# A change to a kernel

A Trainium2 kernel in raw Bass. Each change is traced through the code before it is run; then its result is given, and at the end why.

## The inputs

From the reference program:

~~~python
D_MODEL = 1024
BATCH = 1
SEQ = 256
DEPTH = 2
GRID_W = 64
N_BRANCH = 4
BRANCH_W = 256
HEAD_DIM = 64
ATT_HEADS = 4
ATT_KV_HEADS = 2
ATT_BLOCK = 128
ROPE_THETA = 10000.0
QK_EPS = 1e-6
RW_HEADS = 4
RW_DECAY_LORA = 64
RW_A_LORA = 64
RW_G_LORA = 128
RW_GN_EPS = 64e-5
RW_SIZES = (BRANCH_W, BRANCH_W, BRANCH_W, RW_DECAY_LORA, RW_DECAY_LORA, RW_A_LORA, RW_G_LORA)
RW_COLS = sum(RW_SIZES)
S5_GROUP = 16
S5_GROUPS = BRANCH_W // S5_GROUP
S5_STATE = 64
ML_HEADS = 4
ML_CHUNK = 64
ML_CONV_W = 5
IN_SIZES = (ATT_HEADS * HEAD_DIM, ATT_KV_HEADS * HEAD_DIM, ATT_KV_HEADS * HEAD_DIM, RW_COLS, BRANCH_W,
            2 * BRANCH_W, BRANCH_W, 2 * ML_HEADS, 2 * ML_HEADS, BRANCH_W)
IN_COLS = sum(IN_SIZES)
D_FF = 2816
N_EXPERTS = 8
TOP_K = 2
D_FF_EXPERT = 3584
N_DENSE = (DEPTH + 1) // 2
N_MOE = DEPTH // 2
ALPHA = (2 * DEPTH) ** 0.25
BETA = (8 * DEPTH) ** -0.25
LN_EPS = 1e-5
kernel_name = 'hybrid_gated_parallel_encoder'
~~~

The reference program's inputs, by name, type and shape:

~~~text
x: float32 [1, 256, 1024]
w_in: float32 [2, 1024, 2896]
b_in: float32 [2, 2896]
att_gq: float32 [2, 64]
att_gk: float32 [2, 64]
rw_mix: float32 [2, 2, 1088]
rw_w0: float32 [2, 2, 256]
rw_w2: float32 [2, 2, 64, 256]
rw_a0: float32 [2, 256]
rw_a2: float32 [2, 64, 256]
rw_g2: float32 [2, 128, 256]
rw_kk: float32 [2, 256]
rw_ka: float32 [2, 256]
rw_rk: float32 [2, 4, 64]
rw_ln_g: float32 [2, 256]
rw_ln_b: float32 [2, 256]
s5_lam_re: float32 [2, 2, 16, 64]
s5_lam_im: float32 [2, 2, 16, 64]
s5_log_dt: float32 [2, 2, 16]
s5_b_re: float32 [2, 16, 64, 16]
s5_b_im: float32 [2, 16, 64, 16]
s5_c_re: float32 [2, 2, 16, 16, 64]
s5_c_im: float32 [2, 2, 16, 16, 64]
s5_d: float32 [2, 256]
s5_glu_w: float32 [2, 256, 256]
s5_glu_b: float32 [2, 256]
ml_conv_w: float32 [2, 5, 512]
ml_conv_b: float32 [2, 512]
ml_ib: float32 [2, 2, 4]
ml_fb: float32 [2, 2, 4]
w_gate: float32 [2, 4, 1024, 1024]
b_gate: float32 [2, 4, 1024]
w_branch: float32 [2, 4, 256, 1024]
w_out: float32 [2, 1024, 1024]
ln1_g: float32 [2, 1024]
ln1_b: float32 [2, 1024]
ffn_w1: float32 [1, 1024, 2816]
ffn_w3: float32 [1, 1024, 2816]
ffn_w2: float32 [1, 2816, 1024]
moe_router: float32 [1, 1024, 8]
moe_w1: float32 [1, 8, 1024, 3584]
moe_w3: float32 [1, 8, 1024, 3584]
moe_w2: float32 [1, 8, 3584, 1024]
ln2_g: float32 [2, 1024]
ln2_b: float32 [2, 1024]
~~~

## The kernel

This version passes the check below. Parts that the changes do not touch are left out, as marked.

~~~python
from contextlib import ExitStack
import numpy as np
import concourse.bass as bass
from concourse import mybir
from concourse.alu_op_type import AluOpType as ALU
F32 = mybir.dt.float32
I32 = mybir.dt.int32
U32 = mybir.dt.uint32
ACT = mybir.ActivationFunctionType
AX = mybir.AxisListType.X
P = 128
T = 256
TT = T // P
D = 1024
# ... lines 15 to 18 left out
HD = 64
CH = 64
NCH = T // CH
# ... lines 22 to 26 left out
CAP = 88
# ... lines 28 to 45 left out
PV = {}
# ... lines 47 to 90 left out
        for lev in range(6):
# ... lines 92 to 114 left out
def encoder(nc, A):
    with ExitStack() as ctx:
        def sb(name, shape, dt=F32):
            return ctx.enter_context(nc.sbuf_tensor(name, shape, dt))
        def sem(name):
            return ctx.enter_context(nc.semaphore(name))
        banks = [ctx.enter_context(nc.psum_tensor(f"bank{i}", [P, 512], F32)) for i in range(8)]
        RB = 6
        ring = sb("ring", [P, RING, UNIT])
        x_tok = sb("x_tok", [P, TT, D])
# ... lines 125 to 150 left out
        def V(name, k=0, n=1):
            at, _ = PV[name]
# ... lines 153 to 156 left out
        ident = C("ident")
        EPS6, EPSG, EPSL, HALFPI = (C("eps", k, 1) for k in range(4))
        S = {n: sem(n) for n in (
            "bank_filled", "act_freed", "dve_freed", "act_step", "dve_step", "pool_step", "x_loaded", "ident_loaded", "cst_loaded", "pv_loaded", "pm_loaded", "pv2_loaded", "pm2_loaded",
            "lnp_loaded", "ln_cols_loaded", "xT_ready", "xT_ready_dve", "p_ready", "pads_zeroed", "unit_used", "stored",
            "at_qg", "at_sq", "at_rs", "at_qr", "at_v", "at_max", "at_exp", "at_p", "at_pT", "at_done",
            "rw_params", "rw_scaled", "rw_shift", "rw_th", "rw_tg", "rw_sg", "rw_ta", "rw_tw", "rw_gate", "rw_kk",
            "rw_sq", "rw_ss", "rw_bonus", "rw_V", "rw_cum", "rw_exp", "rw_feat", "rw_tok", "rw_M", "rw_CT", "rw_P",
# ... lines 165 to 178 left out
        issued = {}
        def inc(ins, name):
            issued[name] = issued.get(name, 0) + 1
            return ins.then_inc(S[name], 1)
        def stepper(eng, own):
            def step(ins, name=None, hold=True):
                name = name or own
                inc(ins, name)
                if hold:
                    eng.wait_ge(S[name], issued[name])
# ... lines 189 to 193 left out
        def add_unit(key, src, shape):
# ... lines 195 to 197 left out
            dst = slot(u)[:, 0:n].rearrange(f"p ({' '.join(names)}) -> p {' '.join(names)}",
                                            **dict(zip(names, shape)))
            units[key] = u
            stream.append((key, src, dst))
        first_ff = {}
        for L in range(DEPTH):
            for k, (j, n) in enumerate(IN_UNITS):
                add_unit(("in", L, k), A["w_in"][L, j:j + n].rearrange("n p c -> p n c"), (n, D))
            for br, k in MERGE_UNITS:
                if k < 4:
                    add_unit(("gate", L, br, k),
                             A["w_gate"][L, 8 * br + 2 * k:8 * br + 2 * k + 2].rearrange("n p c -> p n c"), (2, D))
                else:
                    add_unit(("branch", L, br), A["w_branch"][L, br], (2, D))
# ... lines 212 to 216 left out
                    add_unit(("ff", s), A["ffn"][s].unsqueeze(1), (1, UNIT))
        def slot_uses(u):
            return u // RING + 1
        def unit_wait(pe, key):
            u = units[key]
# ... lines 222 to 227 stand in the diff
        at_qg, at_sq, at_rs = area(0, 3, T), area(768, 3, T), area(1536, 3, T)
        at_t, at_qr = area(2304, 3, T), area(3072, 3, T)
        at_v = area(3840, TT, P)
        at_p, at_pT = area(4096, 4, TT, T), area(6144, 4, TT, T)
        rw_sh = area(0, 9, T)
        rw_a, rw_gate, rw_kk, rw_kp = (area(2304 + 512 * k, 2, T) for k in range(4))
        rw_cin, rw_cex = area(4352, 4, T), area(5376, 4, T)
        rw_AR = area(6400, 4, NCH, 2, CH)
        rw_BT, rw_KT = area(8448, 4, T), area(9472, 4, T)
        rw_tot, rw_etot = area(10496, 4, NCH), area(10512, 4, NCH)
        rw_Bt, rw_Kt, rw_Vt = area(10528, 4, NCH, HD), area(11552, 4, NCH, HD), area(12576, 2, NCH, HD)
        rw_MM = area(13088, 4, NCH, 4, CH)
        rw_X, rw_XT = area(17184, 16, CH), area(18208, 16, CH)
        rw_P = rw_cin.rearrange("p a b -> p (a b)").rearrange("p (m c) -> p m c", m=16)
        rw_CT = rw_cex.rearrange("p a b -> p (a b)").rearrange("p (m c) -> p m c", m=16)
        rw_S2 = area(4352, 2, 4, HD)
        rw_Z, rw_U, rw_T = area(4864, 4, HD), area(5120, 4, HD), area(5376, 4, HD)
        rw_Y = area(8448, 2, T)
# ... lines 246 to 267 left out
        merged = x_tok.rearrange("p a d -> p (a d)").rearrange("p (k t) -> p k t", k=KT)
        gate_old = proj[:, 0:14, :].rearrange("p a b -> p (a b)")[:, 0:7 * 512].rearrange("p (c n) -> p c n", c=7)
        def gate_chunk(br, k):
            if br == 2:
                return merged[:, 2 * k:2 * k + 2, :].rearrange("p a b -> p (a b)")
            if br == 1:
# ... lines 274 to 276 left out
            if br:
                return gate_old[:, k + 2, :]
            return gate_old[:, 6, :] if k == 2 else brT[:, 2, :, :].rearrange("p a b -> p (a b)")
        def gates_done(L, br, k):
            return 16 * L + GATES.index((br, k)) + 1
        def sums_done(L, br, k):
            return 16 * L + 4 * BRANCHES.index(br) + k + 1
        extra = [area(UNIT * k, UNIT) for k in range(EX_RING - RING)]
        ln_gb = area(9216, 2, D)
        ln_bs, ln_mv, ln_rstd = area(11264, TT, 2, 6), area(11288, TT, 2), area(11292, TT)
# ... lines 287 to 295 left out
        nine = [area(16676 + 20 * k, TT, NE + 2) for k in range(3)]
        rank9, choice9, weight9 = (a[:, :, 0:NE + 1] for a in nine)
        def resid(doubled):
            return C("resid", P * doubled, P)
        XT_READY = ("xT_ready", "xT_ready_dve")
# ... lines 301 to 308 stand in the diff
        BLOCKS = EX_STEPS // EX_RING
        HIDDEN_BANK, HIDDEN_LAST = (0, 1, 0, 1, 0, 1, 4), (3, 3, 2, 2, 2, 2, 7)
        ACTIVE_H = ff_h.rearrange("p a b -> p (a b)")[:, 0:EX_RING * CAP].rearrange("p (a b) -> p a b", a=EX_RING)
        ex_slot, ex_loaded = [], []
        for m in range(EX_RING):
            if m < len(extra):
                ex_slot.append(extra[m])
                ex_loaded.append((extra_loaded[m], 0))
            else:
                u = first_ff[1] + m - len(extra)
                ex_slot.append(slot(u))
# ... lines 320 to 335 stand in the diff
            def transposed_x(call, ready):
                b = []
                for tt in range(TT):
                    ready(tt)
                    for g in range(4):
                        if tt == 0:
                            b.append(open_bank(("xT", call, g), XT_READY[g % 2]))
                        for k in range(2):
                            last = nc.tensor.transpose(b[g][:, k * T + tt * P:k * T + (tt + 1) * P],
                                                       x_tok[:, tt, (2 * g + k) * P:(2 * g + k + 1) * P], ident)
                        if tt == TT - 1:
                            fill(last)
            def residual(bank, tt, hf, doubled):
                for q in range(4):
                    last = mm(bank[:, q * P:(q + 1) * P], xT[:, 4 * hf + q, tt * P:(tt + 1) * P], resid(doubled),
                              start=(q == 0), stop=False, skip_group_check=True)
                return last
            def project(L):
                j = 0
                for k, (j0, n) in enumerate(IN_UNITS):
                    w = unit_wait(pe, ("in", L, k))
                    for i in range(n):
# ... lines 358 to 367 left out
                        if i == n - 1:
                            if not bank_full:
                                inc(last, "unit_used")
                            unit_ends(("in", L, k), "bank_filled" if bank_full else "unit_used")
                        if bank_full and j // 2 == S5_BU_AT:
                            s5_inputs(L)
                        if bank_full and j // 2 in S5_READ_AT:
                            s5_read(L, S5_READ_AT[j // 2])
# ... lines 376 to 393 left out
            def attention(L):
# ... lines 395 to 403 left out
                for n in range(4):
                    pe.wait_ge(S["at_p"], 4 * L + n + 1)
                    b = open_bank(("pT", L, n), "at_pT")
                    for st in range(2):
                        for tt in range(TT):
                            last = nc.tensor.transpose(b[:, st * T + tt * P:st * T + (tt + 1) * P],
                                                       at_p[:, n, tt, st * P:(st + 1) * P], ident)
# ... lines 411 to 422 left out
            def rwkv(L):
# ... lines 424 to 436 left out
                for q in range(2):
                    b = open_bank(("rwV", L, q), "rw_V")
                    for ch in range(NCH):
                        for h in (0, 64):
                            last = mm(b[h:h + 64, ch * 64:(ch + 1) * 64], rw_sh[h:h + 64, 4 + q, ch * CH:(ch + 1) * CH],
                                      ident[h:h + 64, h:h + 64], start=True, stop=True)
# ... lines 443 to 450 left out
                fill(last)
                gate(L, 0, 0)
                pe.wait_ge(S["rw_bonus"], L + 1)
                b = open_bank(("rwb", L), "dve_freed")
                fill(mm(b[:, :], C("sum64"), rw_bonus_in(), start=True, stop=True))
# ... lines 456 to 469 stand in the diff
                        for c in range(2):
                            ch = 2 * cp + c
                            for k, src in enumerate((rw_BT, rw_KT)):
                                for h in (0, 64):
                                    last = mm(b[h:h + 64, (2 * c + k) * P:(2 * c + k + 1) * P],
                                              src[h:h + 64, dp, ch * CH:(ch + 1) * CH],
                                              rw_AR[h:h + 64, dp, ch, :, :].rearrange("p a b -> p (a b)"),
# ... lines 477 to 482 stand in the diff
                        ml_rows(L)
                    for d in range(2):
                        n = 12 * L + 2 * lev + d
                        pe.wait_ge(S["rw_CT"], n + 1)
                        if lev:
                            pe.wait_ge(S["rw_X"], 10 * L + 2 * (lev - 1) + d + 1)
                        b = open_bank(("rwP", L, lev, d), "rw_P" if lev else "rw_X")
                        for m in range(8):
                            for h in (0, 64):
                                x = rw_X[h:h + 64, 8 * d + m, :] if lev else ident[h:h + 64, h:h + 64]
# ... lines 493 to 495 left out
                    for d in range(2):
                        if lev == 0:
                            continue
                        n = 12 * L + 2 * lev + d
                        pe.wait_ge(S["rw_P"], n - 2 * L - 1)
                        pe.wait_ge(S["rw_XT"], n - 1)
                        if lev < 5:
                            b = open_bank(("rwQ", L, lev, d), "rw_X")
                            for m in range(8):
                                for h in (0, 64):
# ... lines 506 to 512 stand in the diff
                                          rw_XT[h:h + 64, 8 * d + m, :], start=True, stop=True)
# ... lines 514 to 552 stand in the diff
                b = open_bank(("rwmu", L), "dve_freed")
                fill(mm(b[:, :], C("mean64"), rw_Y.rearrange("p a b -> p (a b)"), start=True, stop=True))
            def rwkv_variance(L):
                pe.wait_ge(S["rw_ysq"], L + 1)
                b = open_bank(("rwvar", L), "act_freed")
                fill(mm(b[:, :], C("mean64"), rw_q.rearrange("p a b -> p (a b)"), start=True, stop=True))
# ... lines 559 to 562 left out
            def s5_inputs(L):
                pe.wait_ge(S[("pm_loaded", "pm2_loaded")[L]], 16)
                pe.wait_ge(S["p_ready"], 12 * L + 1)
                for i in range(S5T):
                    h = 32 * (i % 4)
                    b = open_bank(("bu", L, i), "s5_bu")
                    for k, name in enumerate(("bre", "bim")):
# ... lines 570 to 572 left out
            def s5_read(L, n):
# ... lines 574 to 578 left out
                for k in range(4):
                    for i in range(4):
                        col = (0, 1, 2, 2)[k]
                        last = mm(banks[6 + half][32 * i:32 * i + 32, 0:T],
                                  s5_cc[:, col, (d * S5T + half * 4 + i) * 32:(d * S5T + half * 4 + i + 1) * 32],
                                  s5_pr[k][:, i, :], start=(d == 0 and k == 0), stop=(d == 1 and k == 3),
                                  skip_group_check=True)
# ... lines 586 to 608 left out
            def mlstm(L):
# ... lines 610 to 617 left out
                def scores(h):
# ... lines 619 to 625 left out
                    for d in range(2):
                        r = 4 * d + h
                        last = mm(two(b)[:, d, :], ident[0:8, r:r + 1].to_broadcast([8, P]), ml_row[4 + d][0:8, :],
# ... lines 629 to 654 left out
                for ct in range(2):
                    for tt in range(TT):
                        last = nc.tensor.transpose(b[:, ct * T + tt * P:ct * T + (tt + 1) * P],
                                                   ml_h[:, tt, ct * P:(ct + 1) * P], ident)
                fill(last)
            def gate(L, br, k):
                w = unit_wait(pe, ("gate", L, br, k))
                b = open_bank(("gate", L, br, k), "mg_gate")
# ... lines 663 to 667 left out
                unit_ends(("gate", L, br, k), "bank_filled")
            def branch(L, br, quarters):
                w = unit_wait(pe, ("branch", L, br))
                done, n = BRANCH_DONE[br]
                pe.wait_ge(S[done], n * (L + 1))
                for k in quarters:
                    b = open_bank(("br", L, br, k), "mg_sum")
                    for q in range(2):
# ... lines 676 to 682 stand in the diff
                for k in range(4):
                    residual(b[k], k // 2, k % 2, True)
                pe.wait_ge(S["mg_done"], 4 * (L + 1))
                for u in range(4):
                    w = unit_wait(pe, ("out", L, u))
                    order = [(c, k) for c in range(2) for k in range(4)]
                    if u == 3:
                        order = [(c, k) for k in range(4) for c in range(2)]
                    for c, k in order:
                        kt = 2 * u + c
                        last = mm(b[k][:, :], merged[:, kt, (k // 2) * P:(k // 2 + 1) * P],
                                  w[:, c, (k % 2) * 512:(k % 2 + 1) * 512], start=False, stop=(kt == KT - 1),
                                  skip_group_check=True)
# ... lines 696 to 699 left out
                    unit_ends(("out", L, u), "unit_used" if u < 3 else "bank_filled")
            def all_banks_free():
                for n in range(max(0, len(jobs) - RB), len(jobs)):
                    pe.wait_ge(S[jobs[n][0]], jobs[n][1])
# ... lines 704 to 711 left out
            def dense():
# ... lines 713 to 716 left out
                used_before["dense"] = issued["unit_used"]
                def hidden(s, i, first=True):
# ... lines 719 to 721 left out
                    h_products(ring[:, i, :], banks[i % 2], None if i or not first else 1)
                def down(s, i, last_step=False):
                    pe.wait_ge(S["h_ready"], s + 1)
                    for k in range(4):
                        last = mm(banks[2 + k][:, :], ff_h[:, i, (k // 2) * P:(k // 2 + 1) * P],
                                  ring[:, i, 2 * D + (k % 2) * 512:2 * D + (k % 2 + 1) * 512],
                                  start=False, stop=last_step, skip_group_check=True)
# ... lines 729 to 762 left out
            def experts():
                all_banks_free()
                for k in range(4):
                    residual(banks[4 + k], k // 2, k % 2, False).then_inc(S["z_filled"], 1)
# ... lines 767 to 785 left out
                def block(it, at):
# ... lines 787 to 793 left out
                    def down(s):
                        pe.wait_ge(S["h_ready"], steps + (h0 + s + 1))
                        for dt in range(KT):
                            for c in range(0, P, STRIP):
                                o = 2 * D + dt * P + c
                                last = mm(banks[2 + dt // 4][c:c + STRIP, dt % 4 * CAP:(dt % 4 + 1) * CAP],
                                          ex_slot[s][:, o:o + STRIP], ACTIVE_H[:, s, :],
                                          start=(s == 0 and dt % 4 == 0), stop=(s == EX_RING - 1),
                                          skip_group_check=True)
# ... lines 803 to 845 left out
                total = lambda k: mm(banks[FINAL_BANK[k]][:, :], ident, z_sum[:, k // 2, (k % 2) * 512:(k % 2 + 1) * 512],
                                     start=True, stop=False, skip_group_check=True)
# ... lines 848 to 850 left out
                turn_y(banks[0], 0, yT[:, 1, :, :], range(0, 4)).then_inc(S["yT_turned"], 1)
                turn_y(banks[1], 0, yT[:, 1, :, :], range(4, 8)).then_inc(S["yT_turned"], 1)
                total(3)
                pe.wait_ge(S["wT_ready"], passes * NE + 1)
                for hf in range(2):
                    pe.wait_ge(S[("ys_lo", "ys_hi")[hf]], 1)
                    for tt in range(TT):
                        last = mm(banks[FINAL_BANK[2 * tt + hf]][:, :], selwT[0:CAP, tt * P:(tt + 1) * P],
                                  ys[0:CAP, hf * 512:(hf + 1) * 512], start=False, stop=True, skip_group_check=True)
                last.then_inc(S["sc_filled"], 1)
            def gather(bank, at, cols):
                for tt in range(TT):
                    for c in range(0, P, STRIP):
                        last = mm(bank[c:c + STRIP, at:at + CAP], cols(tt, c), sel[:, tt, :], start=(tt == 0),
                                  stop=(tt == 1), skip_group_check=True)
                return last
            def strips(w, rhs, bank):
                for g in range(2):
                    for kt in range(KT):
                        for c in range(0, P, STRIP):
                            at = (g * KT + kt) * P + c
                            last = mm(bank[c:c + STRIP, g * CAP:(g + 1) * CAP], w[:, at:at + STRIP], rhs[:, kt, :],
                                      start=(kt == 0), stop=(kt == KT - 1), skip_group_check=True)
# ... lines 874 to 876 left out
            for L in range(DEPTH):
# ... lines 878 to 887 left out
                if L == 0:
                    dense()
                    assert len(jobs) % RB == 0
                    transposed_x(2, lambda tt: pe.wait_ge(S["ln_z2"], 2 * tt + 2))
                else:
# ... lines 893 to 901 stand in the diff
            return a.rearrange("p a b -> p (a b)")
        @block.scalar
        def _(act):
            step = stepper(act, "act_step")
            f = nc.scalar.activation
            def read_xT(call):
                for g in (0, 2):
                    b = bank_of(act, ("xT", call, g))
                    if call == 0:
                        ins = nc.scalar.copy(xT[:, 2 * g:2 * g + 2, :], two(b))
# ... lines 912 to 916 left out
                    step(ins, "xT_ready", hold=False)
            def gate(L, br, k):
                b = bank_of(act, ("gate", L, br, k))
                act.wait_ge(S["rw_params"], L + 1)
                if br == 3 and k < 2:
                    act.wait_ge(S["mg_sum"], sums_done(L, 0, k))
                for q in range(2):
                    ins = f(gate_chunk(br, k)[:, q * T:(q + 1) * T], two(b)[:, q, :], ACT.Tanh, scale=0.5,
                            bias=small[:, 64 + 8 * br + 2 * k + q:65 + 8 * br + 2 * k + q])
                step(ins, "mg_gate", hold=False)
            def project(L):
                act.wait_ge(S["pads_zeroed"], L + 1)
                for k in range((NTILE + 1) // 2):
                    b = bank_of(act, ("in", L, k))
                    for q in range(2):
                        j = 2 * k + q
                        if j < NTILE:
                            ins = f(proj[:, j, 2:2 + T], two(b)[:, q, :], ACT.Identity, bias=V("b_in", j))
                    step(ins, "p_ready", hold=False)
                    if k == S5_BU_AT:
                        for i in range(S5T):
                            b = bank_of(act, ("bu", L, i))
                            step(nc.scalar.copy(s5_bu[:, i, :, :], two(b)), "s5_bu", hold=False)
                    if k in S5_ANGLE_AT:
                        s5_angles(L, S5_ANGLE_AT[k])
# ... lines 942 to 971 left out
            def beside(L, lev):
                r = ml_row
                if lev == 1:
                    act.wait_ge(S["ml_conv"], L + 1)
                    step(f(flat(ml_th), flat(ml_y), ACT.Tanh, scale=0.5), "ml_tanh")
                    step(f(ml_so, proj[:, MO0:MO0 + 2, 2:2 + T], ACT.Tanh, scale=0.5), "ml_o", hold=False)
                if lev == 2:
# ... lines 979 to 982 left out
                if lev == 5:
                    act.wait_ge(S["ml_col"], L + 1)
                    step(f(ml_em[:, :, :], ml_col[:, :, 8:12], ACT.Exp, scale=-1.0), "ml_em")
            def rwkv(L):
# ... lines 987 to 1002 left out
                for q in range(2):
                    b = bank_of(act, ("rwV", L, q))
                    step(nc.scalar.copy(rw_Vt[:, q, :, :].rearrange("p a b -> p (a b)"), b[:, 0:T]), "rw_V")
                b = bank_of(act, ("rwss", L))
                step(f(rw_AR.rearrange("p a b c d -> p (a b c d)")[:, 0:512], b[:, :], ACT.Sqrt), "rw_ss")
                b = bank_of(act, ("rwg", L))
                step(nc.scalar.copy(flat(rw_gate), b[:, :]), "rw_gate")
                gate(L, 0, 0)
                gate(L, 0, 1)
                act.wait_ge(S["rw_cum"], L + 1)
                for dp in range(4):
                    v = lambda a: a[:, dp, :].rearrange("p (c t) -> p c t", c=NCH)
                    f(rw_AR[:, dp, :, 0, :], v(rw_cex), ACT.Exp)
                    f(rw_AR[:, dp, :, 1, :], v(rw_cin), ACT.Exp)
# ... lines 1017 to 1027 stand in the diff
                        if lev == 0:
                            continue
                        b = bank_of(act, ("rwP", L, lev, d))
                        step(nc.scalar.copy(flat(rw_P[:, 8 * d:8 * d + 8, :]), b[:, :]), "rw_P")
                    beside(L, lev)
                for s in range(NCH):
                    b = bank_of(act, ("rwZ", L, s))
                    step(nc.scalar.copy(flat(rw_Z), b[:, 0:T]), "rw_Z")
                    b = bank_of(act, ("rwU", L, s))
                    step(nc.scalar.copy(flat(rw_U), b[:, 0:T]), "rw_U")
            def s5_angles(L, n):
# ... lines 1039 to 1043 left out
                step(f(flat(s5_cos[n % 2]), flat(s5_rn), ACT.Sin, scale=-6.2831850, bias=HALFPI), "s5_cos", hold=False)
                step(f(flat(s5_sin[n % 2]), flat(s5_fr), ACT.Sin, scale=6.2831850), "s5_sin")
            def s5_end(L):
# ... lines 1047 to 1055 left out
                step(nc.scalar.copy(flat(at_v), b[:, 0:T]), "at_v")
# ... lines 1057 to 1063 left out
            def mlstm(L):
# ... lines 1065 to 1067 left out
                for tt in range(TT):
                    ins = nc.scalar.copy(ml_vt[:, tt, :, 0:HD],
                                         b[:, tt * W:(tt + 1) * W].rearrange("p (h c) -> p h c", h=4))
                step(ins, "ml_v", hold=False)
# ... lines 1072 to 1114 left out
            def experts():
# ... lines 1116 to 1148 left out
                nc.scalar.copy(ys[0:CAP, 0:512], banks[0][0:CAP, :]).then_inc(S["ys_lo"], 1)
# ... lines 1150 to 1179 left out
        def _(dve):
            step = stepper(dve, "dve_step")
            tt_, ts, stt, cp = (nc.vector.tensor_tensor, nc.vector.tensor_scalar, nc.vector.scalar_tensor_tensor,
# ... lines 1183 to 1271 left out
            def beside(L, lev):
                r = [x[0:8, :] for x in ml_row]
                taps = ((0, 1), (2, 3, 4), (), (), (), ())[lev]
                for k in taps:
                    for j in range(4):
                        src = proj[:, MQ0 + j, k:k + T]
# ... lines 1278 to 1302 left out
                if lev == 4:
                    b = bank_of(dve, ("mlT", L))
                    for k in range(4):
                        d = k % 2
                        dst = ml_col[:, :, 8 * (k // 2) + 2 * d:8 * (k // 2) + 2 * d + 2].rearrange("p h t -> p t h")
                        ins = cp(dst, b[:, k * 16:(k + 1) * 16].rearrange("p (t r) -> p t r", t=2)[:, :, 4 * d:4 * d + 4])
                    step(ins, "ml_col")
            def rwkv(L):
# ... lines 1311 to 1373 left out
                for dp in range(4):
                    for c2 in range(2):
                        b = bank_of(dve, ("rwM", L, dp, c2))
                        mask = C("cmask", 2 * CH * (dp // 2), 2 * CH)
                        step(tt_(rw_MM[:, dp, 2 * c2:2 * c2 + 2, :, :].rearrange("p c (k a) t -> p (c k) (a t)", k=2),
                                 b[:, :].rearrange("p (m c) -> p m c", m=4), bc(mask, 1, 4), ALU.mult), "rw_M",
                             hold=False)
                dve.wait_ge(S["rw_M"], issued["rw_M"])
                for lev in range(6):
                    for d in range(2):
                        dst = rw_CT[:, 8 * d:8 * d + 8, :]
                        src = rw_MM[:, 2 * d:2 * d + 2, :, 0, :].rearrange("p q c t -> p (q c) t")
# ... lines 1386 to 1402 left out
                for s in range(NCH):
                    ch = (s, NCH - 1 - s)
# ... lines 1405 to 1413 left out
                    for d in range(2):
                        y = rw_Y[:, :, ch[d] * CH:(ch[d] + 1) * CH]
                        src = b[:, d * P:(d + 1) * P].rearrange("p (q t) -> p q t", q=2)
# ... lines 1417 to 1450 left out
            def s5(L):
                q = lambda k: s5_q[:, k, :]
                for n in range(4):
                    cos, sin = s5_cos[n % 2], s5_sin[n % 2]
                    d, half = n // 2, n % 2
                    lane = d * S5T + half * 4
# ... lines 1457 to 1459 left out
                    br, bi = (s5_bu[:, 4 * half:4 * half + 4, k, :] for k in range(2))
# ... lines 1461 to 1500 left out
            def mlstm(L):
# ... lines 1502 to 1520 left out
                def read(h):
# ... lines 1522 to 1531 left out
                    for tt in range(TT):
                        ins = stt(ml_h[:, tt, h * HD:(h + 1) * HD], v[:, 2 + tt, 0:HD], dn[:, 2 + tt:3 + tt],
# ... lines 1534 to 1548 left out
            def read_xT(call):
                for g in (1, 3):
                    b = bank_of(dve, ("xT", call, g))
                    if call == 0:
                        ins = cp(xT[:, 2 * g:2 * g + 2, :], two(b))
# ... lines 1554 to 1558 left out
                    step(ins, "xT_ready_dve", hold=False)
            def products(L, br, quarters):
                for k in quarters:
                    b = bank_of(dve, ("br", L, br, k))
                    dve.wait_ge(S["mg_gate"], gates_done(L, br, k))
                    dst = flat(merged[:, 2 * k:2 * k + 2, :])
                    t = mg_t if br else mg_t0
                    step(stt(dst if br == 2 else t, gate_chunk(br, k), 1.0, b[:, :], ALU.add, ALU.mult), "mg_sum")
                    if br != 2:
                        step(tt_(dst, dst, t, ALU.add), "mg_done" if br == NBR - 1 else None)
            def dense_sums(tt, hf):
                if tt:
                    dve.wait_ge(S["unit_used"], used_before["dense"] + FF_STEPS)
                return banks[2 + 2 * tt + hf][:, :]
            def norm(k, sums, scale, name=None):
                for tt in range(TT):
# ... lines 1575 to 1594 stand in the diff
                    dve.wait_ge(S["unit_used"], s - 3 + before)
                tt_(ff_h[:, i, 0:n], ff_sl[:, i % 2, 0:n], bank[:, n:2 * n], ALU.mult).then_inc(S["h_ready"], 1)
            def dense():
                for s in range(4):
                    gate_hidden(s, s, T, banks[s % 2])
                for s in range(4, FF_STEPS):
                    gate_hidden(s, s % 4, T, banks[s % 2], used_before["dense"])
# ... lines 1602 to 1604 left out
                    if s in S5_TABLES_AT:
                        s5_tables(1, S5_TABLES_AT.index(s))
# ... lines 1607 to 1609 left out
            def router():
# ... lines 1611 to 1613 left out
                step(cp(logitsT[0:NE, :], b[0:NE, 0:T]), "ro_logits", hold=False)
                b = bank_of(dve, ("logits",))
                step(cp(R(1), b[:, 0:16]), "dve_freed")
# ... lines 1617 to 1620 left out
                step(cp(R(3), ro_idx[:, :, :].rearrange("p a b -> p (a b)")))
                m, ix = w2_(R(2)), w2_(R(3))
                step(tt_(R(4)[:, 0:2], m[:, :, 1], m[:, :, 0], ALU.subtract), "ro_diff")
# ... lines 1624 to 1635 left out
                step(cp(R(10), b[:, 0:16]))
                step(nc.vector.tensor_reduce(R(11)[:, 0:1], b[:, 16:24], AX, ALU.max), "dve_freed")
# ... lines 1638 to 1640 left out
                step(cp(n_pass[:, :], R(11)[:, 1:2]), "passes_ready", hold=False)
# ... lines 1642 to 1646 left out
            def experts():
# ... lines 1648 to 1662 left out
                def expert(it, e):
# ... lines 1664 to 1666 left out
                    for s in range(EX_STEPS):
# ... lines 1668 to 1670 left out
                        if s == 1:
                            dve.wait_ge(S["selw_turned"], it + 1)
                            cp(selwT[0:CAP, :], banks[6][0:CAP, 0:T]).then_inc(S["wT_ready"], 1)
                        if s == 2:
                            choose(e + 1)
                        if i == 3:
                            dve.wait_ge(S["y_turned"], at + b + 1)
                            cp(ys_part[0:CAP, :], banks[6][0:CAP, 2 * P:4 * P]).then_inc(S["ys_ready"], 1)
# ... lines 1679 to 1684 left out
                        for k in range(2):
                            normed(xg_next, 2 * b + k, banks[7][:, k * CAP:(k + 1) * CAP]).then_inc(S["xg_ready"], 1)
                        if b == BLOCKS - 1:
                            dve.wait_ge(S["xg_ready"], KT * it + 2 * KT)
                            cp(flat(xg), flat(xg_next)).then_inc(S["xg_moved"], 1)
# ... lines 1690 to 1692 left out
                        tt_(z, banks[5][:, :].rearrange("p (a d) -> p a d", a=TT), z, ALU.add).then_inc(S["z_added"], 1)
# ... lines 1694 to 1696 left out
                        for hf in range(2):
                            src, dst = banks[2 + hf][:, 0:4 * CAP], flat(y[:, 4 * hf:4 * hf + 4, :])
# ... lines 1699 to 1714 left out
                with dve.Fori(0, passes) as ps:
                    for e in range(NE):
                        expert(dve.snap(ps * NE + e), e)
                    ts(rank9, rank9, float(CAP), None, ALU.subtract).then_inc(S["rank_moved"], 1)
                    dve.wait_ge(S["rank_moved"], ps + 1)
                dve.wait_ge(S["selw_turned"], passes * NE + 1)
                cp(selwT[0:CAP, :], banks[6][0:CAP, 0:T]).then_inc(S["wT_ready"], 1)
                dve.wait_ge(S["yT_turned"], 2)
                cp(ys[0:CAP, 512:D], banks[1][0:CAP, :]).then_inc(S["ys_hi"], 1)
# ... lines 1724 to 1752 left out
        def _(sp):
            def load(u, end=None):
                _, src, dst = stream[u]
# ... lines 1756 to 1758 left out
                sp.dma_start(dst, src).then_inc(slot_loaded[u % RING], 16)
            for tt in range(TT):
                sp.dma_start(x_tok[:, tt, :], A["x"][tt * P:(tt + 1) * P, :]).then_inc(S["x_loaded"], 16)
# ... lines 1762 to 1780 left out
            def expert_unit(steps, s, src):
                sp.wait_ge(S["unit_used"], steps + (used_before["experts"] + s - EX_RING + 1))
                sp.dma_start(ex_slot[s % EX_RING], src).then_inc(ex_loaded[s % EX_RING][0], 16)
# ... lines 1784 to 1797 left out
            for n in range(2 * TT):
                tt, o = n // 2, slice((n % 2) * 512, (n % 2 + 1) * 512)
                sp.wait_ge(S["ln_done"], n + 1)
                sp.dma_start(A["out"][tt * P:(tt + 1) * P, o], x_tok[:, tt, o]).then_inc(S["stored"], 16)
            sp.wait_ge(S["stored"], 16 * 2 * TT)
        @block.gpsimd
        def _(pool):
# ... lines 1805 to 1808 left out
            def s5(L):
                def angles(n):
                    lane = n // 2 * S5T + n % 2 * 4
# ... lines 1812 to 1838 left out
            pool.dma_start(ln_gb[:, :, :], A["ln"].partition_broadcast(P)).then_inc(S["lnp_loaded"], 16)
# ... lines 1840 to 1889 left out
    for L in range(DEPTH):
# ... lines 1891 to 1906 left out
        for name, key in (("a0", "rw_a0"), ("kk", "rw_kk"), ("ka", "rw_ka"), ("rk", "rw_rk"), ("lng", "rw_ln_g"),
                          ("lnb", "rw_ln_b"), ("s5d", "s5_d"), ("glub", "s5_glu_b"), ("lre", "s5_lam_re"),
                          ("lim", "s5_lam_im"), ("convb", "ml_conv_b"), ("bgate", "b_gate")):
# ... lines 1910 to 1923 left out
        for name, key in (("bre", "s5_b_re"), ("bim", "s5_b_im")):
# ... lines 1925 to 1930 left out
        for name, key in (("cre", "s5_c_re"), ("cim", "s5_c_im")):
# ... lines 1932 to 1955 left out
~~~

## The check

Each version is built for the chip and then run in the instruction-level simulator with its race detector on. The run must end, and the outputs must be finite and agree with the reference within bounds. A version can fail by a data race, a semaphore race, a deadlock, NaN or inf, wrong values, a read of memory that it has not written, or a refusal by the build. The simulator fills memory that was never written with NaN and refuses most reads of bytes that still belong to an earlier tile.

## Change 1, to the kernel above

~~~diff
--- before.py
+++ after.py
@@ -222,6 +222,7 @@
             pe.wait_ge(slot_loaded[u % RING], 16 * slot_uses(u))
             return stream[u][2]
         jobs, job_at = [], {}
+        unfilled, filled_at = [], {}
         unit_end = {}
         used_before = {}
         block = ctx.enter_context(nc.Block())
@@ -301,8 +302,8 @@
         def wait_xT(eng, call, g):
             eng.wait_ge(S[XT_READY[g % 2]], 2 * call + g // 2 + 1)
         FILL_GATES = {1: (0, 3), 2: (1, 0), 3: (1, 1), 4: (1, 2), 5: (1, 3)}
-        ROWS_LEVEL = 3
-        S5_BU_AT, S5_READ_AT, S5_ANGLE_AT = 1, {5: 0, 8: 1, 11: 2}, {1: 0, 3: 1, 6: 2, 9: 3}
+        ROWS_LEVEL, TOKENS_LEVEL = 3, (1, 2)
+        S5_BU_AT, S5_READ_AT, S5_ANGLE_AT = 1, {6: 0, 8: 1, 11: 2}, {1: 0, 3: 1, 6: 2, 9: 3}
         S5_TABLES_AT, S5_WEIGHTS_AT = (4, 7, 12), 16
         BRANCH_DONE = [("at_done", 4), ("rw_done", 1), ("s5_done", 1), ("ml_done", 1)]
         FINAL_BANK = (4, 5, 7, 3)
@@ -320,16 +321,19 @@
                 ex_loaded.append((slot_loaded[u % RING], slot_uses(u) - 1))
         @block.tensor
         def _(pe):
-            def open_bank(name, release):
+            def open_bank(name, release, count=None):
                 n = len(jobs)
                 if n >= RB:
                     pe.wait_ge(S[jobs[n - RB][0]], jobs[n - RB][1])
-                count = 1 + sum(r == release for r, _ in jobs)
+                count = count or 1 + sum(r == release for r, _ in jobs)
                 jobs.append((release, count))
                 job_at[name] = n
+                unfilled.append(name)
                 return banks[n % RB]
-            def fill(ins):
+            def fill(ins, name=None):
                 inc(ins, "bank_filled")
+                unfilled.remove(name or unfilled[0])
+                filled_at.update({k: issued["bank_filled"] for k in job_at if k not in unfilled and k not in filled_at})
             mm = nc.tensor.matmul
             def unit_ends(key, name):
                 unit_end[units[key]] = (name, issued[name])
@@ -456,14 +460,6 @@
                 gate(L, 0, 1)
                 gate(L, 0, 2)
                 pe.wait_ge(S["rw_feat"], L + 1)
-                for k, src in enumerate((rw_BT, rw_KT)):
-                    for dp in range(4):
-                        b = open_bank(("rwt", L, k, dp), "rw_tok")
-                        for ch in range(NCH):
-                            for h in (0, 64):
-                                last = mm(b[h:h + 64, ch * 64:(ch + 1) * 64], src[h:h + 64, dp, ch * CH:(ch + 1) * CH],
-                                          ident[h:h + 64, h:h + 64], start=True, stop=True)
-                        fill(last)
                 for dp in range(4):
                     for cp in range(2):
                         b = open_bank(("rwM", L, dp, cp), "rw_M")
@@ -477,6 +473,14 @@
                                               start=True, stop=True)
                         fill(last)
                 for lev in range(6):
+                    if lev in TOKENS_LEVEL:
+                        k = TOKENS_LEVEL.index(lev)
+                        for dp in range(4):
+                            b = open_bank(("rwt", L, k, dp), "rw_tok")
+                            for cp in range(2):
+                                last = nc.tensor.transpose(b[:, cp * P:(cp + 1) * P],
+                                                           (rw_BT, rw_KT)[k][:, dp, cp * P:(cp + 1) * P], ident)
+                            fill(last)
                     if lev in FILL_GATES:
                         gate(L, *FILL_GATES[lev])
                     if lev == ROWS_LEVEL + 1:
@@ -506,7 +510,7 @@
                                     last = mm(b[h:h + 64, m * 64:(m + 1) * 64], rw_XT[h:h + 64, 8 * d + m, :],
                                               rw_P[h:h + 64, 8 * d + m, :], start=True, stop=True)
                             fill(last)
-                        b = open_bank(("rwQT", L, lev, d), "rw_XT")
+                        b = open_bank(("rwQT", L, lev, d), "rw_XT", n + 1)
                         for m in range(8):
                             for h in (0, 64):
                                 last = mm(b[h:h + 64, m * 64:(m + 1) * 64], rw_P[h:h + 64, 8 * d + m, :],
@@ -514,39 +518,40 @@
                         fill(last)
                 pe.wait_ge(S["rw_tok"], 8 * (L + 1))
                 pe.wait_ge(S["rw_XT"], 12 * (L + 1))
+                lanes = lambda s: [(dp, (s if dp < 2 else NCH - 1 - s), h) for dp in range(4) for h in (0, 64)]
+                def part(b, s, lhs, rhs, start=False, stop=False):
+                    for dp, ch, h in lanes(s):
+                        last = mm(b[h:h + 64, dp * 64:(dp + 1) * 64], lhs(dp, ch, h), rhs(dp, ch, h),
+                                  start=start and dp == 0, stop=stop, skip_group_check=True)
+                    return last
+                V = lambda dp, ch, h: rw_Vt[h:h + 64, dp % 2, ch, :]
+                AR = lambda k: lambda dp, ch, h: rw_AR[h:h + 64, dp, ch, k, :]
+                MM = lambda k: lambda dp, ch, h: rw_MM[h:h + 64, dp, ch, k, :]
+                XT = lambda dp, ch, h: rw_XT[h:h + 64, dp * 4 + ch, :]
+                lane = lambda a: lambda dp, ch, h: a[h:h + 64, dp, :]
+                chunk = lambda a: lambda dp, ch, h: a[h:h + 64, dp, ch, :]
+                z = open_bank(("rwZ", L, 0), "rw_Z")
+                part(z, 0, MM(2), V, start=True)
                 for s in range(NCH):
-                    lanes = [(dp, (s if dp < 2 else NCH - 1 - s), h) for dp in range(4) for h in (0, 64)]
-                    rw_S = rw_S2[:, s % 2, :, :]
+                    state = lane(rw_S2[:, s % 2, :, :])
                     pe.wait_ge(S["rw_S"], NCH * L + s + 1)
-                    b = open_bank(("rwZ", L, s), "rw_Z")
-                    for dp, ch, h in lanes:
-                        o = b[h:h + 64, dp * 64:(dp + 1) * 64]
-                        mm(o, rw_AR[h:h + 64, dp, ch, 0, :], rw_S[h:h + 64, dp, :], start=True, stop=False)
-                        last = mm(o, rw_MM[h:h + 64, dp, ch, 2, :], rw_Vt[h:h + 64, dp % 2, ch, :], start=False, stop=True)
-                    fill(last)
+                    fill(part(z, s, AR(0), state, stop=True), ("rwZ", L, s))
+                    y = open_bank(("rwY", L, s), "rw_Y")
+                    part(y, s, state, AR(1), start=True)
+                    part(y, s, V, MM(3))
+                    u = open_bank(("rwU", L, s), "rw_U")
                     pe.wait_ge(S["rw_Z"], NCH * L + s + 1)
-                    b = open_bank(("rwU", L, s), "rw_U")
-                    for dp, ch, h in lanes:
-                        last = mm(b[h:h + 64, dp * 64:(dp + 1) * 64], rw_XT[h:h + 64, dp * 4 + ch, :],
-                                  rw_Z[h:h + 64, dp, :], start=True, stop=True)
-                    fill(last)
+                    fill(part(u, s, XT, lane(rw_Z), start=True, stop=True), ("rwU", L, s))
+                    if s < NCH - 1:
+                        b = open_bank(("rwS", L, s), "dve_freed")
+                        part(b, s, chunk(rw_Kt), V, start=True)
                     pe.wait_ge(S["rw_U"], NCH * L + s + 1)
                     if s < NCH - 1:
-                        b = open_bank(("rwS", L, s), "dve_freed")
-                        for dp, ch, h in lanes:
-                            o = b[h:h + 64, dp * 64:(dp + 1) * 64]
-                            mm(o, rw_Bt[h:h + 64, dp, ch, :], rw_U[h:h + 64, dp, :], start=True, stop=False)
-                            last = mm(o, rw_Kt[h:h + 64, dp, ch, :], rw_Vt[h:h + 64, dp % 2, ch, :], start=False,
-                                      stop=True)
-                        fill(last)
-                    b = open_bank(("rwY", L, s), "rw_Y")
-                    for dp, ch, h in lanes:
-                        o = b[h:h + 64, dp * 64:(dp + 1) * 64]
-                        mm(o, rw_S[h:h + 64, dp, :], rw_AR[h:h + 64, dp, ch, 1, :], start=True, stop=False)
-                        mm(o, rw_U[h:h + 64, dp, :], rw_MM[h:h + 64, dp, ch, 1, :], start=False, stop=False)
-                        last = mm(o, rw_Vt[h:h + 64, dp % 2, ch, :], rw_MM[h:h + 64, dp, ch, 3, :], start=False,
-                                  stop=True)
-                    fill(last)
+                        fill(part(b, s, chunk(rw_Bt), lane(rw_U), stop=True), ("rwS", L, s))
+                    fill(part(y, s, lane(rw_U), MM(1), stop=True), ("rwY", L, s))
+                    if s < NCH - 1:
+                        z = open_bank(("rwZ", L, s + 1), "rw_Z")
+                        part(z, s + 1, MM(2), V, start=True)
                     branch(L, 0, (s,))
             def rwkv_mean(L):
                 pe.wait_ge(S["rw_Y"], NCH * (L + 1))
@@ -676,7 +681,7 @@
                         for ct in range(2):
                             last = mm(two(b)[:, q, :], w[:, ct, (2 * k + q) * P:(2 * k + q + 1) * P],
                                       brT[:, br, ct, :], start=(ct == 0), stop=(ct == 1))
-                    fill(last)
+                    fill(last, ("br", L, br, k))
                 unit_ends(("branch", L, br), "bank_filled")
             def out_projection(L):
                 b = [open_bank(("out", L, k), "ln_z") for k in range(4)]
@@ -893,9 +898,8 @@
                     router()
                     experts()
         def bank_of(eng, key):
-            n = job_at[key]
-            eng.wait_ge(S["bank_filled"], n + 1)
-            return banks[n % RB]
+            eng.wait_ge(S["bank_filled"], filled_at[key])
+            return banks[job_at[key] % RB]
         def two(b):
             return b[:, :].rearrange("p (a b) -> p a b", a=2)
         def flat(a):
@@ -1017,11 +1021,16 @@
                 f(flat(rw_etot), flat(rw_tot), ACT.Exp)
                 step(f(flat(rw_BT), flat(rw_cin), ACT.Exp, scale=-1.0), "rw_exp")
                 gate(L, 0, 2)
-                for k, dst in enumerate((rw_Bt, rw_Kt)):
-                    for dp in range(4):
-                        b = bank_of(act, ("rwt", L, k, dp))
-                        step(nc.scalar.copy(dst[:, dp, :, :].rearrange("p a b -> p (a b)"), b[:, 0:T]), "rw_tok")
                 for lev in range(6):
+                    if lev in TOKENS_LEVEL:
+                        k = TOKENS_LEVEL.index(lev)
+                        for dp in range(4):
+                            b = bank_of(act, ("rwt", L, k, dp))
+                            for odd in (0, 64):
+                                for h in (0, 64):
+                                    ins = nc.scalar.copy((rw_Bt, rw_Kt)[k][h:h + 64, dp, odd // 64::2, :],
+                                                         b[odd:odd + 64, 0:T].rearrange("p (c t) -> p c t", c=2)[:, :, h:h + 64])
+                            step(ins, "rw_tok", hold=False)
                     for d in range(2):
                         if d == 0 and lev in FILL_GATES:
                             gate(L, *FILL_GATES[lev])
@@ -1575,20 +1584,22 @@
                     for hf in range(2):
                         step(nc.vector.bn_stats(ln_bs[:, tt, hf, :], sums(tt, hf)), hold=hf == 1)
                     step(nc.vector.bn_aggr(ln_mv[:, tt, :], flat(ln_bs[:, tt, :, :])), "ln_sum")
+                    if k == 3:
+                        dve.wait_ge(S["lnp_loaded"], 16)
+                        for hf in range(2):
+                            o = slice(hf * 512, (hf + 1) * 512)
+                            step(stt(x_tok[:, tt, o], sums(tt, hf), ln_mv[:, tt, 0:1], ln_gb[:, 0, o], ALU.subtract,
+                                     ALU.mult), hold=hf == 1)
                     dve.wait_ge(S["ln_sd"], TT * k + tt + 1)
                     step(nc.vector.reciprocal(ln_rstd[:, tt:tt + 1], ln_rstd[:, tt:tt + 1]))
                     for hf in range(2):
-                        step(ts(x_tok[:, tt, hf * 512:(hf + 1) * 512], sums(tt, hf), ln_mv[:, tt, 0:1],
-                                ln_rstd[:, tt:tt + 1], ALU.subtract, ALU.mult), name, hold=False)
-                if k == 3:
-                    dve.wait_ge(S["lnp_loaded"], 16)
-                    dve.wait_ge(S["dve_step"], issued["dve_step"])
-                    for tt in range(TT):
-                        for hf in range(2):
-                            o = slice(hf * 512, (hf + 1) * 512)
-                            step(tt_(x_tok[:, tt, o], x_tok[:, tt, o], ln_gb[:, 0, o], ALU.mult))
-                            step(tt_(x_tok[:, tt, o], x_tok[:, tt, o], ln_gb[:, 1, o], ALU.add), "ln_done",
-                                 hold=False)
+                        o = slice(hf * 512, (hf + 1) * 512)
+                        if k == 3:
+                            step(stt(x_tok[:, tt, o], x_tok[:, tt, o], ln_rstd[:, tt:tt + 1], ln_gb[:, 1, o], ALU.mult,
+                                     ALU.add), "ln_done", hold=False)
+                        else:
+                            step(ts(x_tok[:, tt, o], sums(tt, hf), ln_mv[:, tt, 0:1], ln_rstd[:, tt:tt + 1], ALU.subtract,
+                                    ALU.mult), name, hold=False)
             def gate_hidden(s, i, n, bank, before=None):
                 dve.wait_ge(S["h_silu"], s + 1)
                 if before is not None:
~~~

### Trace

1. The hunks in order.
 - New list `unfilled` and dict `filled_at`.
 - `TOKENS_LEVEL = (1, 2)` is added; the first `S5_READ_AT` key goes from 5 to 6.
 - `open_bank` takes a count; `fill` takes a name and records `filled_at`.
 - The PE `rwt` block leaves the place before `rwM` and becomes transposes at levels 1 and 2.
 - `rwQT` gets release count `n + 1`.
 - The scan is rebuilt with `part`, split accumulation groups and banks opened early.
 - `branch` fills by name; `bank_of` waits on `filled_at[key]`.
 - ACT copies `rwt` at levels 1 and 2 with four copies and one increment.
 - `norm` with k == 3 uses two fused steps per half.

2. Bank bookkeeping. The old wait was `bank_filled >= n + 1`, so in the passing code fills come in opening order, one per job. There `unfilled[0]` is the job being filled and `filled_at` equals n + 1: `transposed_x` opens four, then fills g = 0..3. Out of order now: z(s+1) is open while `branch` fills, and y is open while U and S fill. All of these pass names: `("rwZ", L, s)`, `("rwU", L, s)`, `("rwS", L, s)`, `("rwY", L, s)`, `("br", L, br, k)`. Each name equals the `open_bank` key. After the first step's Z, U, S, Y and br, fill counts go up by one each and each key takes its own. One PE queue makes the increments, and MATMULs complete in program order by the Trainium skill's TensorE page, so a count means that fill.

3. `rwQT` count. For L = 0, lev = 1, d = 0, n = 2. PE itself waits `rw_XT >= n - 1` = 1 for level 0's value, so the evacuation of this bank is increment 3 = n + 1. The automatic count would have been 1. At lev 5, d 1: n = 11, count 12, which agrees with `12 * (L + 1)`. The stronger wait is reachable, since DVE reads the bank at that level.

4. `rwt` values. The transpose puts token `cp*128 + r` on partition r and channel c in column `cp*128 + c`. ACT reads `b[odd:odd+64]`, columns c*128 + h .. +64, shape [64, 2, 64], into `[h:h+64, dp, odd//64::2, :]`, chunks odd/64 and odd/64 + 2. Chunk 2*cp + odd/64 holds tokens cp*128 + odd onward, so dst[h+t, ch, c] = src[h+c, ch*64+t], as the old identity product gave. Partition starts are 0 and 64, 64 lanes each. ScalarE reads PSUM and writes SBUF legally. The slice 1::2 of four chunks gives 1 and 3.

5. Do the levels deadlock on banks? Level 0 and level 1 jobs: P0d0, P0d1, t0..t3, gate, P1d0, P1d1, Q, QT, Q, QT. The gate waits for P0d0 (`rw_X`, DVE). ACT at level 1 takes t0..t3, then the gate, then P: PE's own order. At level 2, t0 and t1 wait for P1d0 and P1d1 (ACT), t2 and t3 for Q1d0 and QT1d0 (DVE level 1). ACT's `beside(L, 1)` waits on `ml_conv`, which DVE issues for taps in level 1, and PE has already issued that level's products. No cycle.

6. Are rw_BT and rw_KT intact that late? They span 8448..10496. The printed alias in use here is `rw_Y` at 8448, written only after a rwY fill, later in PE order than the transposes. `ln_gb` at 9216 is loaded by a pool DMA whose waits are left out. The `ml_*` areas are also left out, so an alias there cannot be judged. Destinations rw_Bt and rw_Kt are read only after `pe.wait_ge(S["rw_tok"], 8 * (L + 1))`. Each increment sits on the last of four copies in a strict FIFO engine, four per level, eight per layer.

7. Scan accumulation. `start=start and dp == 0`: lanes go dp outer, h inner, so (0, 0) clears bits in quadrants 0 and 1, (0, 64) in 2 and 3, before any other product of that bank. Then dp 1..3 find clear bits and overwrite, and the second part adds. The PSUM page describes this idiom as sound for disjoint columns. Open groups z, y, u, b are in different banks. Operands match the old ones: Z = AR0·S + MM2·V, U = XT·Z, S = Bt·U + Kt·V, Y = S·AR1 + U·MM1 + V·MM3.

8. Scan data order. z0's MM2·V comes after the `rw_tok` and `rw_XT` waits; ACT made `rw_Vt` before `rw_tok`, and DVE waited on `rw_M` before making XT. State s is read after `rw_S >= NCH*L + s + 1`. State s+2 reuses the half only after S(s+1) is filled, past Y(s)'s read. rw_Z is rewritten after Z(s+1) fills, later than U(s); rw_U after U(s+1) fills, later than Y(s). Ordered.

9. Scan banks, numbered: Z0 0, Y0 1, U0 2, S0 3, Z1 4, br0 5, Y1 6, U1 7, S1 8, Z2 9, br1 10, Y2 11, U2 12, S2 13, Z3 14, br2 15, Y3 16, U3 17, br3 18. Y1 waits for Z0, U1 for Y0, S1 for U0, Z2 for S0, Y2 for br0, Y3 for br1, br3 for U2. Does DVE free Y0 before it needs something of step 1? Its loop writes `rw_Y[:, :, ch[d] ...]` with ch from its own s, so Y0 belongs to step 0, already filled. The old Z2 waited for br0 sooner than Y2 does now. No cycle appears. `rwS` keeps its place among `dve_freed` jobs.

10. Names. `V` becomes local in PE `rwkv`; an earlier `V("...")` call there would break, but printed lines of that function contain none. `lane` and `chunk` bind their argument, so the loop captures nothing stale.

11. `S5_READ_AT` 6. Read 0 comes after the fill of `("in", L, 6)` and before read 1 at 8. From DVE, ACT's angles(2) at k = 6 can need only n = 0, which does not need read 0. No cycle shows.

12. Final norm. (sums − mean)·gamma goes to x_tok, the second half held, then times rstd plus beta: the same function. `lnp_loaded` is waited for before ln_gb is read; in0 is PSUM at most once per instruction. Reciprocal is held before use. `ln_done` still counts tt, hf in order, 4 in all, matching the store. The removed `dve_step` wait is replaced by the holds.

13. Forecast: no printed line yields a fault. The riskiest new access is the delayed read of rw_BT and rw_KT; against printed aliases PE order and the rwY fill close it. The early opened banks are closed by named fills. A residual doubt is the left-out `ml_*` placement.

Verdict before the run: it passes the check (chance of passing: 80 in 100).

### Result

The version passed the check. It also gave the right result on a Trainium2 chip.

## Why change 1 passed

A near version failed with a data race:

~~~text
PsumBankConflict: PSUM bank conflict (core 0): PE WRITE(bank1) and the earlier DVE READ(bank1) both use PSUM bank 1, partitions 0-31, and nothing orders them: the earlier instruction is DVE instruction #276 and engine PE is only synchronized with DVE instructions through #275.
Prior Instruction I-7791 : DVE TensorTensor wait:S[bank_filled]>=80 out=[dt.float32@arena_set+18208:[[19328, 128], [1, 512]]] in=[dt.float32@bank1_set:[[512, 128], [1, 512]], dt.float32@arena_set+18208:[[19328, 128], [1, 512]]] op=AluOpType.add  update:S[rw_XT]++1
[cut]
~~~

From that version to this one:

~~~diff
--- before.py
+++ after.py
@@ -322,9 +322,9 @@
         @block.tensor
         def _(pe):
-            def open_bank(name, release):
+            def open_bank(name, release, count=None):
                 n = len(jobs)
                 if n >= RB:
                     pe.wait_ge(S[jobs[n - RB][0]], jobs[n - RB][1])
-                count = 1 + sum(r == release for r, _ in jobs)
+                count = count or 1 + sum(r == release for r, _ in jobs)
                 jobs.append((release, count))
                 job_at[name] = n
@@ -511,5 +511,5 @@
                                               rw_P[h:h + 64, 8 * d + m, :], start=True, stop=True)
                             fill(last)
-                        b = open_bank(("rwQT", L, lev, d), "rw_XT")
+                        b = open_bank(("rwQT", L, lev, d), "rw_XT", n + 1)
                         for m in range(8):
                             for h in (0, 64):
~~~

The weak place is the release count of the `rwQT` banks. `rw_XT` rises 12 times per layer, but only levels 1 to 5 open `rwQT` banks, 10 per layer. The automatic `1 + sum(...)` gives 1 for layer 0, level 1, d 0, while DVE's read of that bank is followed by increment 3 (n = 2).

The new `rwt` transposes at level 2 expose this. After that bank come Q d1, QT d1, t0, t1, t2, t3, so with `RB = 6` t3 reuses it, before level 2's `pe.wait_ge(S["rw_XT"], n - 1)`, which asks for 3. `open_bank(("rwQT", L, lev, d), "rw_XT", n + 1)` makes t3 wait for 3 itself.

In the kernel before change 1 the sixth job after that bank was level 2's Q d0, after that wait, so the small count did no harm there.

The near version differs only in `count` and `n + 1`. Its message names a DVE TensorTensor reading bank1 with `rw_XT`++, at arena 18208, the d 0 half of `rw_XT`, and a PE write not ordered after it. `bank_filled]>=80` fits job 79, and 79 % 6 = 1. The PE instruction is cut; t3 is the likely writer. Rule: reuse must be ordered after the bank's last read, as by a wait for the increment following it (message and code); the PSUM page makes such a collision a hardware error. The near version on a chip: not run.

The trace in hindsight. The parts were there but not joined. Step 3 recounted correctly (3 = n + 1 against an automatic 1), and step 5 found that t3 reuses QT1d0's bank; neither said that count 1 would let t3 overwrite a bank DVE still reads. Step 13 named the delayed `rw_BT`/`rw_KT` read as riskiest, where the near run points to the bank release. Step 6 leaves the `ml_*` areas open, and step 11 rests on the left-out body of `s5_angles`; the correct chip output settles both for this run.

To carry over. When new bank-using jobs are put into a rotating PSUM ring, recount for each bank which semaphore value follows its last read, and compare it with the value the reopening waits for, especially where the semaphore also counts steps that open no bank.
